# A change to a kernel

A Trainium2 kernel in Tile for eight cores. Each change is traced through the code before it is run; then its result is given, and at the end why.

## The inputs

From the reference program:

~~~python
D_MODEL = 1024
BATCH = 1
SEQ = 1024
DEPTH = 2
HEAD_DIM = 64
Q_HEADS = 8
KV_HEADS = 2
GROUP = Q_HEADS // KV_HEADS
ATTN_WIDTH = Q_HEADS * HEAD_DIM
KV_WIDTH = KV_HEADS * HEAD_DIM
WINDOW = 128
BLOCK = 128
POOL_WIDTH = D_MODEL - ATTN_WIDTH
POOL_WINDOWS = (2, 4, 8, 16)
POOL_GROUPS = len(POOL_WINDOWS)
POOL_GC = POOL_WIDTH // POOL_GROUPS
EVEN_IN = ATTN_WIDTH + 2 * KV_WIDTH + ATTN_WIDTH + POOL_WIDTH + POOL_WIDTH
EVEN_MIX = ATTN_WIDTH + POOL_WIDTH
CONV_WIDTH = D_MODEL
CONV_K = 31
ODD_IN = 3 * CONV_WIDTH
EPS = 1e-6
NEG = -1e30
N_EVEN = (DEPTH + 1) // 2
N_ODD = DEPTH // 2
DEPTH_2 = 1
N_META = 16
D_MIX = D_MODEL
D_ATTN = D_MIX // 2
N_ATTN_HEADS = D_ATTN // HEAD_DIM
D_CONV = D_MIX - D_ATTN
N_CONV_GROUPS = D_CONV // HEAD_DIM
CONV_WIDTH_2 = 3
D_FF = 4 * D_MODEL
Q_BLOCK = 128
EPS_2 = 1e-5
NEG_INF = -1e30
D_IN_PROJ = 3 * D_ATTN + N_ATTN_HEADS + 3 * D_CONV
_drawn_inputs = setup_float32
def setup_float32(seed=0):
    out = dict(first_inputs(seed))
    for name, value in second_inputs(seed + 1).items():
        if name != "x":
            out[name + "_2"] = value
    return out
def setup_float32(seed=0):
    import zlib
    import numpy as np
    out = dict(_drawn_inputs(seed))
    spreads = {}
    factors = {'a_sinks': 3.003,
     'c_ln_b': 3.596,
     'norm_mix_g_2': 3.249,
     'out_norm_g_2': 40.784,
     'norm_mlp_g_2': 12.432,
     'final_norm_g_2': 19.163}
    for name, (base, spread) in spreads.items():
        noise = np.random.default_rng([zlib.crc32(name.encode()), seed]).standard_normal(out[name].shape)
        drawn = base * np.exp(spread * noise) if base else spread * noise
        out[name] = __import__('jax').numpy.asarray(drawn.astype(out[name].dtype))
    for name, factor in factors.items():
        out[name] = (out[name] * factor).astype(out[name].dtype)
    return out
def setup_inputs():
    return {k: jnp.asarray(v).astype(jnp.bfloat16) for k, v in setup_float32(0).items()}
~~~

## The kernel

This version passes the check below.

~~~python
from contextlib import ExitStack
import numpy as np
import ml_dtypes
from concourse import mybir
import concourse.bass as bass
BF = mybir.dt.bfloat16
F32 = mybir.dt.float32
AF = mybir.ActivationFunctionType
OP = mybir.AluOpType
AX = mybir.AxisListType
PE = mybir.EngineType.PE
SP = mybir.EngineType.SP
G8 = [list(range(8))]
NEG = -1e30
def input_shard_spec():
    return {}
def _consts():
    bf = ml_dtypes.bfloat16
    ident = np.eye(128, dtype=np.float32)
    q = np.arange(128)[:, None]
    j = np.arange(256)[None, :]
    dist = q + 128 - j
    base = np.where((dist >= 0) & (dist < 128), -dist, NEG).astype(np.float32)
    base0 = np.where(j < 128, NEG, base)
    tri = np.where(np.arange(128)[None, :] <= q, 0.0, NEG)
    blk = (np.arange(128)[:, None] // 64 == np.arange(128)[None, :] // 64) / 64.0
    i4 = (np.arange(128)[:, None] % 32 == np.arange(32)[None, :])
    le = (np.arange(128)[:, None] <= np.arange(128)[None, :])
    last = np.repeat((np.arange(128) == 127)[:, None], 128, axis=1)
    m9 = np.zeros((128, 1040))
    for b in range(9):
        m9[b, b * 128:(b + 1) * 128] = 1.0
    fixed = np.concatenate([ident, tri, blk, i4, le, last, m9], axis=1).astype(bf)
    percore = np.stack([base0] + [base] * 7).astype(bf)
    row = np.zeros((8, 4 * 128 + 2), dtype=np.float32)
    for c in range(8):
        t = c * 128 + np.arange(128)
        for g, w in enumerate((2, 4, 8, 16)):
            row[c, g * 128:(g + 1) * 128] = 1.0 / np.minimum(t + 1, w)
        row[c, 512] = 1.0 if c > 0 else 0.0
        row[c, 513] = 0.0 if c > 0 else 1.0
    return fixed, percore, row
def kernel(tc, ins, outs):
    nc = tc.nc
    pid = nc.partition_id()
    fixed_np, percore_np, row_np = _consts()
    fixed_d = nc.inline_tensor(fixed_np, name="fixed_tab")
    percore_d = nc.inline_tensor(percore_np, name="percore_tab")
    row_d = nc.inline_tensor(row_np, name="row_tab")
    with tc.sbuf_pool(name="wts", bufs=9) as wp, \
         tc.sbuf_pool(name="cst", bufs=1) as cp, \
         tc.sbuf_pool(name="keep", bufs=1) as keep_, ExitStack() as phase, \
         tc.psum_pool(name="ps", bufs=2) as pp, \
         tc.manual_schedule(engines={PE, SP}):
        cur = {}
        def after(d, p):
            tc.add_manual_dep(d.ins, p.ins.name, mybir.DependencyInfo(mybir.DependencyClass.NoSync, mybir.DependencyReason.DATA))
        pool_pow = []
        def chain(d, p):
            tc.add_manual_dep(d.ins, p.ins.name, mybir.DependencyInfo(mybir.DependencyClass.Sync, mybir.DependencyReason.DATA))
        def new_phase(name):
            phase.close()
            cur["p"] = phase.enter_context(tc.sbuf_pool(name=name, bufs=1, reuse_waits="tile"))
        new_phase("early")
        def act(shape, dt, name, bufs=1, tag=None):
            return cur["p"].tile(shape, dt, name=name, tag=tag or name, bufs=bufs)
        def keep(shape, dt, name, bufs=1, tag=None):
            return keep_.tile(shape, dt, name=name, tag=tag or name, bufs=bufs)
        def big(dt=F32, shape=None):
            return pp.tile(shape or [128, 1024], dt, name="big", tag="big", bufs=2)
        def mm(dt=F32, shape=None):
            return pp.tile(shape or [128, 512], dt, name="mm", tag="mm", bufs=2)
        def tp(shape=None, dt=BF):
            return pp.tile(shape or [128, 8, 128], dt, name="tp", tag="tp", bufs=2)
        last_w = []
        def wload(src, width=512, kt=8):
            t = wp.tile([128, kt, width], BF, name="w", tag="w")
            d = nc.sync.dma_start(out=t[:], in_=src)
            if len(last_w) >= 3:
                chain(d, last_w[-3])
            if hold:
                chain(d, hold.pop())
            last_w.append(d)
            return t
        hold = []
        def colchunk(name, c0, n=512):
            src = ins[name][0].rearrange("(k p) n -> p k n", p=128)
            return wload(src[:, :, c0:c0 + n], n)
        x_prev = cp.tile([128, 1024], BF, name="x_prev")
        x_own = cp.tile([128, 1024], BF, name="x_own")
        xin = ins["x"][0]
        nc.sync.dma_start(out=x_own[:], in_=xin[bass.ds(pid * 128, 128), :])
        pp_ = (pid + 7) % 8
        nc.sync.dma_start(out=x_prev[:], in_=xin[bass.ds(pp_ * 128, 128), :])
        fixed = cp.tile([128, 1712], BF, name="fixed")
        nc.scalar.dma_start(out=fixed[:, 0:416], in_=fixed_d[:, 0:416])
        ident = fixed[:, 0:128]
        tri = fixed[:, 128:256]
        blk1 = fixed[:, 256:384]
        i4 = fixed[:, 384:416]
        le_b = fixed[:, 416:544]
        last_b = fixed[:, 544:672]
        m9 = fixed[0:9, 672:1712]
        gb4 = cp.tile([128, 4, 1024], BF, name="gb4")
        def gload(i, src):
            nc.sync.dma_start(out=gb4[:, i], in_=src.partition_broadcast(128).rearrange("p o n -> p (o n)"))
        gload(0, ins["pre_norm"][0:1, :])
        w_kv = colchunk("a_w_in", 512, 256)
        dwv = cp.tile([124, 2, 128], BF, name="dwv")
        nc.scalar.dma_start(out=dwv[:], in_=ins["c_dw_w"][0].rearrange("t o (k p) -> (t o k) p", p=128).rearrange("(b r) p -> r b p", b=2))
        base = cp.tile([128, 256], BF, name="base")
        nc.scalar.dma_start(out=base[:], in_=percore_d[bass.ds(pid, 1)].rearrange("o p n -> (o p) n"))
        sinks = cp.tile([128, 8], BF, name="sinks")
        nc.scalar.dma_start(out=sinks[:], in_=ins["a_sinks"][0:1, :].partition_broadcast(128).rearrange("p o n -> p (o n)"))
        w_q = colchunk("a_w_in", 0)
        rowt = cp.tile([128, 514], F32, name="rowt")
        nc.sync.dma_start(out=rowt[:], in_=row_d[bass.ds(pid, 1), :].partition_broadcast(128).rearrange("p o n -> p (o n)"))
        flag = rowt[:, 512:513]
        nflag = rowt[:, 513:514]
        w_ga = colchunk("a_w_in", 768)
        w_u = colchunk("a_w_in", 1280)
        poolw = cp.tile([128, 4, 128], BF, name="poolw")
        nc.sync.dma_start(out=poolw[:], in_=ins["b_pool_w"][0].rearrange("g c d -> c g d"))
        vec = cp.tile([64, 128], BF, name="vec")
        r = 0
        off = {}
        def vrow(name, apx, n):
            nonlocal r
            off[name] = r
            nc.sync.dma_start(out=vec[r:r + n, :], in_=apx)
            r += n
        vrow("psc", ins["b_pool_scale"][0].rearrange("(k p) -> k p", p=128), 4)
        vrow("dwb", ins["c_dw_b"][0].rearrange("(k p) -> k p", p=128), 8)
        vrow("lng", ins["c_ln_g"][0].rearrange("(k p) -> k p", p=128), 8)
        vrow("lnb", ins["c_ln_b"][0].rearrange("(k p) -> k p", p=128), 8)
        vrow("ong", ins["out_norm_g_2"][0].rearrange("(k p) -> k p", p=128), 8)
        vrow("cw2", ins["conv_w_2"][0].rearrange("t (k p) -> (t k) p", p=128), 12)
        nvec = r
        w_gb = colchunk("a_w_in", 1792)
        gpost = cp.tile([128, 2, 1024], BF, name="gpost")
        nc.sync.dma_start(out=gpost[:], in_=ins["post_norm"][:, :].partition_broadcast(128))
        w_o = [colchunk("ab_w_out", 0), colchunk("ab_w_out", 512)]
        gload(1, ins["pre_norm"][1:2, :])
        w2src = ins["w_in_2"][0].rearrange("(k p) n -> p k n", p=128)
        meta = cp.tile([16, 1024], BF, name="meta")
        bf8 = cp.tile([128, 8], BF, name="bf8")
        bfm = cp.tile([16, 1], BF, name="bfm")
        nc.sync.dma_start(out=fixed[:, 416:1712], in_=fixed_d[:, 416:1712])
        wf = cp.tile([128, 8, 8], BF, name="wf")
        wkm = cp.tile([128, 8, 64], BF, name="wkm")
        wvm = cp.tile([128, 8, 64], BF, name="wvm")
        wfm = cp.tile([128, 8, 1], BF, name="wfm")
        gfin = cp.tile([128, 1024], BF, name="gfin")
        def late_loads():
            nc.sync.dma_start(out=bf8[:], in_=ins["b_f_2"][0:1, :].partition_broadcast(128).rearrange("p o n -> p (o n)"))
            nc.sync.dma_start(out=bfm[:], in_=ins["b_f_2"][0:1, bass.ds(pid, 1)].partition_broadcast(16).rearrange("p o n -> p (o n)"))
            nc.sync.dma_start(out=meta[:], in_=ins["meta_tokens_2"][:, :])
            gload(2, ins["norm_mix_g_2"][:, :])
            nc.sync.dma_start(out=wf[:], in_=w2src[:, :, 1536:1544])
            nc.sync.dma_start(out=wkm[:], in_=w2src[:, :, bass.ds(pid * 64 + 512, 64)])
            nc.sync.dma_start(out=wvm[:], in_=w2src[:, :, bass.ds(pid * 64 + 1024, 64)])
            nc.sync.dma_start(out=wfm[:], in_=w2src[:, :, bass.ds(pid + 1536, 1)])
            gload(3, ins["norm_mlp_g_2"][:, :])
            nc.sync.dma_start(out=gfin[:], in_=ins["final_norm_g_2"].rearrange("(o n) -> o n", o=1).partition_broadcast(128).rearrange("p o n -> p (o n)"))
        def pv(name, n):
            return vt[:, off[name]:off[name] + n]
        slid = cp.tile([128, 8, 128], BF, name="slid")
        for h in range(8):
            nc.vector.tensor_scalar(slid[:, h, :], ident, float(2.0 ** -(h + 1)), None, op0=OP.mult)
        ones = cp.tile([128, 128], BF, name="ones")
        nc.vector.memset(ones[:], 1.0)
        nsink = cp.tile([128, 8], F32, name="nsink")
        nc.vector.tensor_scalar(nsink[:], sinks[:], -1.0, None, op0=OP.mult)
        def bc(apx, n):
            return apx.unsqueeze(2).to_broadcast([apx.shape[0], apx.shape[1], n])
        mhalf = cp.tile([128, 1], F32, name="mhalf")
        nc.vector.memset(mhalf[:], -0.5)
        epst = cp.tile([128, 2], F32, name="epst")
        nc.vector.memset(epst[:, 0:1], 1e-5)
        nc.vector.memset(epst[:, 1:2], 64e-5)
        log_set = [False]
        def rsqrt(out, v, eps):
            n, w = v.shape
            if log_set[0]:
                e = epst[0:n, 0:1] if eps == 1e-5 else epst[0:n, 1:2]
                nc.scalar.activation(out, v, AF.Ln, bias=e)
                nc.scalar.activation(out, out, AF.Exp, scale=-0.5)
            else:
                assert w == 1
                nc.gpsimd.tensor_scalar(out, v, eps, None, op0=OP.add)
                nc.gpsimd.tensor_tensor(out, out, mhalf[0:n, :], op=OP.pow)
        def msq(halves, n, eps, nm):
            sq = keep([128, 1024], BF, "sqj")
            ss = keep([n, 2], F32, "ss_" + nm)
            for i, hx in enumerate(halves):
                nc.scalar.activation(sq[0:n, 512 * i:512 * i + 512], hx, AF.Square, scale=1.0 / 32, accum_out=ss[:, i:i + 1])
            rs = keep([n, 1], F32, "rs_" + nm)
            nc.vector.scalar_tensor_tensor(rs[:], ss[:, 0:1], eps, ss[:, 1:2], op0=OP.add, op1=OP.add)
            if log_set[0]:
                nc.scalar.activation(rs[:], rs[:], AF.Ln)
                nc.scalar.activation(rs[:], rs[:], AF.Exp, scale=-0.5)
            else:
                pool_pow.append(nc.gpsimd.tensor_tensor(rs[:], rs[:], mhalf[0:n, :], op=OP.pow))
            return rs
        def norm_T(halves, n, eps, g, dst, nm, lo=None):
            xg = keep([128, 2, 512], F32, "xg")
            for i, hx in enumerate(halves):
                nc.vector.tensor_tensor(xg[0:n, i], hx, g[0:n, 512 * i:512 * i + 512], op=OP.mult)
            rs = msq(halves, n, eps, nm)
            xn = keep([128, 2, 512], BF, "xn")
            nc.vector.tensor_scalar(xn[0:n, 0], xg[0:n, 0], rs[:], None, op0=OP.mult)
            nc.scalar.mul(xn[0:n, 1], xg[0:n, 1], rs[:])
            srcs = [(xn, dst)]
            if lo is not None:
                xl = keep([128, 2, 512], BF, "xl")
                for i in range(2):
                    nc.vector.scalar_tensor_tensor(xl[0:n, i], xg[0:n, i], rs[:], xn[0:n, i], op0=OP.mult, op1=OP.subtract)
                srcs.append((xl, lo))
            for sx, d in srcs:
                for i in range(2):
                    t = tp([128, 4, n])
                    for k in range(4):
                        nc.tensor.transpose(t[:, k, :], sx[0:n, i, k * 128:(k + 1) * 128], ident[0:n, 0:n])
                    if i == 0:
                        nc.vector.tensor_copy(d[:, 0:4], t[:])
                    else:
                        nc.scalar.copy(d[:, 4:8], t[:])
        def halves_of(t):
            return [t[:, 0:512], t[:, 512:1024]]
        def proj_T(out, w, c0, rhs, n, m=128):
            for k in range(8):
                nc.tensor.matmul(out, w[:, k, c0:c0 + m], rhs(k), start=(k == 0), stop=(k == 7))
        dp = tp([128, 2, 124])
        for b in range(2):
            nc.tensor.transpose(dp[:, b, :], dwv[:, b, :], ident[0:124, 0:124])
        dwt = cp.tile([128, 8, 32], BF, name="dwt")
        nc.vector.memset(dwt[:], 0.0)
        nc.vector.tensor_scalar(dwt[:, :, 0:31], dp[:].rearrange("p b r -> p (b r)").rearrange("p (t k) -> p k t", k=8), 0.5, None, op0=OP.mult)
        diag_ops = []
        diagT = act([128, 8, 32, 32], BF, "diagT")
        for c in range(8):
            d = nc.gpsimd.tensor_tensor(diagT[:, c], i4.unsqueeze(1).to_broadcast([128, 32, 32]), dwt[:, c].unsqueeze(2).to_broadcast([128, 32, 32]), op=OP.mult)
            diag_ops.append(d)
        identf = cp.tile([128, 128], F32, name="identf")
        nc.gpsimd.tensor_copy(identf[:], ident)
        onesf = cp.tile([128, 128], F32, name="onesf")
        nc.gpsimd.memset(onesf[:], 1.0)
        xnT = act([128, 8, 256], BF, "xnT")
        norm_T(halves_of(x_own), 128, 1e-6, gb4[:, 0], xnT[:, :, 128:256], "o")
        norm_T(halves_of(x_prev), 128, 1e-6, gb4[:, 0], xnT[:, :, 0:128], "p")
        for d in diag_ops:
            after(d, pool_pow[-1])
        def xo(k):
            return xnT[:, k, 128:256]
        ps = mm(shape=[128, 256])
        proj_T(ps[:], w_kv, 0, lambda k: xnT[:, k, :], 256)
        kT = act([128, 2, 256], BF, "kT")
        for kv in range(2):
            nc.scalar.copy(kT[0:64, kv, :], ps[64 * kv:64 * kv + 64, :])
            nc.vector.tensor_copy(kT[64:128, kv, :], ps[64 * kv:64 * kv + 64, :])
        ps = mm(shape=[128, 2, 128])
        for b in range(2):
            for k in range(8):
                nc.tensor.matmul(ps[:, b, :], xnT[:, k, b * 128:(b + 1) * 128], w_kv[:, k, 128:256],
                                 start=(k == 0), stop=(k == 7))
        v0 = act([128, 2, 128], BF, "v0")
        nc.vector.tensor_copy(v0[:], ps[:])
        ps = mm(shape=[128, 4, 128])
        for g in range(4):
            proj_T(ps[:, g, :], w_q, g * 128, xo, 128)
        qT = act([128, 4, 128], BF, "qT")
        nc.scalar.mul(qT[:], ps[:], 0.125)
        P = act([128, 8, 256], F32, "P")
        Pb16 = act([128, 8, 256], BF, "Pb16")
        nmx = act([128, 8], F32, "nmx")
        rmax = act([128, 8], F32, "rmax")
        ssum = act([128, 8], F32, "ssum")
        sc = []
        for half in range(2):
            s4 = big(shape=[128, 2, 2, 256])
            sc.append(s4)
            for pr in range(2):
                for e in range(2):
                    h = half * 4 + pr * 2 + e
                    sl = slice(64 * (h % 2), 64 * (h % 2) + 64)
                    o = s4[:, e, pr, :]
                    nc.tensor.matmul(o, qT[sl, h // 2, :], kT[sl, h // 4, :], start=True, stop=False)
                    nc.tensor.matmul(o, slid[:, h, :], base[:], start=False, stop=True)
            hs = slice(half * 4, half * 4 + 4)
            nc.vector.tensor_reduce(rmax[:, hs].rearrange("p (c b) -> p b c", b=2), s4[:], AX.X, OP.max)
            nc.vector.scalar_tensor_tensor(nmx[:, hs], rmax[:, hs], -1.0, nsink[:, hs], op0=OP.mult, op1=OP.min)
            for e in range(4):
                h = half * 4 + e
                nc.scalar.activation(P[:, h, :], s4[:, e % 2, e // 2, :], AF.Exp, bias=nmx[:, h:h + 1], accum_out=ssum[:, h:h + 1])
        ps = mm(shape=[128, 4, 128])
        for g in range(4):
            proj_T(ps[:, g, :], w_ga, g * 128, xo, 128)
        gsil = act([128, 4, 4, 128], F32, "gsil")
        tga = gsil[:, 0]
        nc.scalar.activation(tga, ps[:], AF.Tanh, scale=0.5)
        sga = gsil[:, 1]
        nc.vector.scalar_tensor_tensor(sga, tga, 1.0, ps[:], op0=OP.add, op1=OP.mult)
        uT = act([128, 4, 144], F32, "uT")
        for gp in range(2):
            ps = mm(shape=[128, 2, 144])
            for g in range(2):
                for k in range(8):
                    nc.tensor.matmul(ps[:, g, :], w_u[:, k, (gp * 2 + g) * 128:(gp * 2 + g + 1) * 128],
                                     xnT[:, k, 112:256], start=(k == 0), stop=(k == 7))
            nc.scalar.copy(uT[:, gp * 2:gp * 2 + 2, 16:144], ps[:, :, 16:144])
            nc.vector.tensor_scalar(uT[:, gp * 2:gp * 2 + 2, 0:16], ps[:, :, 0:16], flag, None, op0=OP.mult)
        ps = mm(shape=[128, 4, 128])
        for g in range(4):
            proj_T(ps[:, g, :], w_gb, g * 128, xo, 128)
        tgb = gsil[:, 2]
        nc.scalar.activation(tgb, ps[:], AF.Tanh, scale=0.5)
        sgb = gsil[:, 3]
        nc.vector.scalar_tensor_tensor(sgb, tgb, 1.0, ps[:], op0=OP.add, op1=OP.mult)
        esk = act([128, 8], F32, "esk")
        nc.vector.tensor_tensor(esk[:], nmx[:], nsink[:], op=OP.subtract)
        nc.scalar.activation(esk[:], esk[:], AF.Exp)
        den = act([128, 8], F32, "den")
        nc.vector.tensor_tensor(den[:], ssum[:], esk[:], op=OP.add)
        nc.vector.reciprocal(den[:], den[:])
        PT = act([128, 8, 2, 128], BF, "PT")
        for h in range(8):
            nc.vector.tensor_scalar(Pb16[:, h, :], P[:, h, :], den[:, h:h + 1], 0.5, op0=OP.mult, op1=OP.mult)
        yT = act([128, 8, 128], BF, "yT")
        for half in range(2):
            t = tp([128, 4, 2, 128])
            for e in range(4):
                for b in range(2):
                    nc.tensor.transpose(t[:, e, b, :], Pb16[:, half * 4 + e, b * 128:(b + 1) * 128], ident)
            if half == 0:
                nc.vector.tensor_copy(PT[:, 0:4], t[:])
            else:
                nc.scalar.copy(PT[:, 4:8], t[:])
        ps = mm(shape=[128, 4, 128])
        for h in range(8):
            for b in range(2):
                nc.tensor.matmul(ps[64 * (h % 2):64 * (h % 2) + 64, h // 2, :], v0[:, b, 64 * (h // 4):64 * (h // 4) + 64],
                                 PT[:, h, b, :], start=(b == 0), stop=(b == 1))
        nc.vector.tensor_tensor(yT[:, 0:4, :], ps[:], sga, op=OP.mult)
        vp = tp([128, nvec])
        nc.tensor.transpose(vp[:], vec[0:nvec, :], ident[0:nvec, 0:nvec])
        vt = cp.tile([128, nvec], F32, name="vt")
        nc.vector.tensor_copy(vt[:], vp[:])
        psc_h = cp.tile([128, 4], F32, name="psc_h")
        nc.vector.tensor_scalar(psc_h[:], pv("psc", 4), 0.5, None, op0=OP.mult)
        lnt = cp.tile([128, 2, 8], F32, name="lnt")
        nc.vector.tensor_scalar(lnt[:, 0], pv("lng", 8), 0.5, None, op0=OP.mult)
        nc.vector.tensor_scalar(lnt[:, 1], pv("lnb", 8), 0.5, None, op0=OP.mult)
        s2 = act([128, 4, 144], F32, "s2")
        s4_ = act([128, 4, 144], F32, "s4_")
        s8 = act([128, 4, 144], F32, "s8")
        pm = act([128, 4, 128], F32, "pm")
        pb = act([128, 4, 128], BF, "pb")
        gp = nc.gpsimd
        gp.tensor_tensor(s2[:, :, 1:144], uT[:, :, 1:144], uT[:, :, 0:143], op=OP.add)
        gp.tensor_tensor(s4_[:, 1:4, 3:144], s2[:, 1:4, 3:144], s2[:, 1:4, 1:142], op=OP.add)
        gp.tensor_tensor(s8[:, 2:4, 7:144], s4_[:, 2:4, 7:144], s4_[:, 2:4, 3:140], op=OP.add)
        rw = rowt[:, 0:512].rearrange("p (g t) -> p g t", g=4)
        gp.tensor_tensor(pm[:, 3, :], s8[:, 3, 16:144], s8[:, 3, 8:136], op=OP.add)
        gp.tensor_tensor(pm[:, 3, :], pm[:, 3, :], rw[:, 3, :], op=OP.mult)
        gp.tensor_tensor(pm[:, 0, :], s2[:, 0, 16:144], rw[:, 0, :], op=OP.mult)
        gp.tensor_tensor(pm[:, 1, :], s4_[:, 1, 16:144], rw[:, 1, :], op=OP.mult)
        gp.tensor_tensor(pm[:, 2, :], s8[:, 2, 16:144], rw[:, 2, :], op=OP.mult)
        nc.vector.tensor_tensor(pb[:], pm[:], uT[:, :, 16:144], op=OP.subtract)
        ps = mm(shape=[128, 4, 128])
        for g in range(4):
            nc.tensor.matmul(ps[:, g, :], poolw[:, g, :], pb[:, g, :], start=True, stop=True)
        for g in range(4):
            nc.vector.scalar_tensor_tensor(yT[:, 4 + g, :], ps[:, g, :], psc_h[:, g:g + 1], sgb[:, g, :], op0=OP.mult, op1=OP.mult)
        def out_proj(lhs, ws, order=tuple(range(8))):
            o = [mm(), mm()]
            for n in range(2):
                for i, k in enumerate(order):
                    nc.tensor.matmul(o[n][:], lhs[:, k, :], ws[n][:, k, :], start=(i == 0), stop=(i == 7))
            return o
        def post_res(o, xres, layer, nm):
            tmp = keep([128, 2, 512], F32, "xg")
            for i in range(2):
                nc.vector.tensor_tensor(tmp[:, i], o[i][:], gpost[:, layer, 512 * i:512 * i + 512], op=OP.mult)
            rs = msq([o[0][:], o[1][:]], 128, 1e-6, nm)
            xn_ = keep([128, 1024], F32, "xr_" + nm)
            for i in range(2):
                sl = slice(512 * i, 512 * i + 512)
                nc.vector.scalar_tensor_tensor(xn_[:, sl], tmp[:, i], rs[:], xres[:, sl], op0=OP.mult, op1=OP.add)
            return xn_
        o = out_proj(yT, w_o)
        w_c = {}
        for n in ("a0", "b0", "a1", "b1", "g0", "g1"):
            w_c[n] = colchunk("c_w_in", {"a": 0, "b": 1024, "g": 2048}[n[0]] + 512 * int(n[1]))
        late_loads()
        w_co = [colchunk("c_w_out", 0), colchunk("c_w_out", 512)]
        x1 = post_res(o, x_own[:], 0, "l0")
        hT = act([128, 8, 128], BF, "hT")
        norm_T(halves_of(x1), 128, 1e-6, gb4[:, 1], hT[:], "h1")
        def ho(k):
            return hT[:, k, :]
        Gl = act([128, 8, 164], BF, "Gl")
        nc.gpsimd.memset(Gl[:, :, 160:164], 0.0)
        hsrc = act([128, 8, 32], BF, "hsrc")
        for j in range(2):
            ab = big(shape=[128, 2, 4, 128])
            for q in range(4):
                proj_T(ab[:, 0, q, :], w_c["a%d" % j], q * 128, ho, 128)
            for q in range(4):
                proj_T(ab[:, 1, q, :], w_c["b%d" % j], q * 128, ho, 128)
            tb = act([128, 4, 128], F32, "tb", tag=("s2", "s8")[j])
            nc.scalar.activation(tb[:], ab[:, 1], AF.Tanh, scale=0.5)
            nc.vector.scalar_tensor_tensor(Gl[:, 4 * j:4 * j + 4, 32:160], tb[:], 1.0, ab[:, 0], op0=OP.add, op1=OP.mult)
        nc.vector.tensor_copy(hsrc[:], Gl[:, :, 128:160])
        hall = act([128, 8, 8, 32], BF, "hall", tag="xnT")
        def exchange(dst, src, acq, **pat):
            with tc.collective(replica_groups=G8, shared_outs=[acq], sems=1) as cc:
                (recv,) = cc.sems
                inc = cc.remote_dma_broadcast_einops(dst, src, remote_sem=recv, **pat)
                cc.wait_inc(recv, inc, acquire=[acq])
        exchange(hall[:], hsrc[:], hall[:], repeat="R p a f -> S p R a f")
        vpid = nc.vector.partition_id()
        prevs = (vpid + 7) % 8
        hc = nc.vector.tensor_scalar(Gl[:, :, 0:32], hall[:, bass.ds(prevs, 1)].rearrange("p o a f -> p (o a) f"), flag, None, op0=OP.mult)
        tg = act([128, 8, 128], F32, "tg", tag="P")
        sg = act([128, 8, 128], F32, "sg")
        cf = act([128, 8, 128], F32, "cf")
        cfb = act([128, 8, 128], BF, "cfb", tag="PT")
        sqc = act([128, 8, 128], BF, "sqc", tag="Pb16")
        def gate(j):
            gps = mm(shape=[128, 4, 128])
            for q in range(4):
                proj_T(gps[:, q, :], w_c["g%d" % j], q * 128, ho, 128)
            sl = slice(4 * j, 4 * j + 4)
            nc.scalar.activation(tg[:, sl], gps[:], AF.Tanh, scale=0.5)
            nc.vector.scalar_tensor_tensor(sg[:, sl], tg[:, sl], 1.0, gps[:], op0=OP.add, op1=OP.mult)
        def conv1(cs):
            z = act([128, 4, 3, 131], BF, "z%d" % cs[0], tag="gsil" if cs[0] == 3 else "xnT")
            zp = [big(shape=[128, 2, 512]) for _ in range(2)]
            for ci, c in enumerate(cs):
                for kk in range(8):
                    for g in range(4):
                        sl = slice(32 * g, 32 * g + 32)
                        nc.tensor.matmul(zp[g // 2][:, g % 2, ci * 131:ci * 131 + 131],
                                         diagT[sl, c, 4 * kk:4 * kk + 4, :].rearrange("p j m -> p (j m)"),
                                         Gl[sl, c, 2 + 4 * kk:133 + 4 * kk], start=(kk == 0), stop=(kk == 7))
            n = len(cs) * 131
            for h in range(2):
                src = zp[h][:, :, 0:n]
                dst = z[:, 2 * h:2 * h + 2].rearrange("p g c s -> p g (c s)")[:, :, 0:n]
                if h == 0:
                    nc.vector.tensor_copy(dst, src)
                else:
                    nc.scalar.copy(dst, src)
            return z
        cps = {}
        def conv2(cs, z):
            for ci, c in enumerate(cs):
                if c % 4 == 0:
                    cps[c // 4] = tp([128, 4, 128], F32)
                o_ = cps[c // 4]
                for j in range(4):
                    for g in range(4):
                        nc.tensor.matmul(o_[32 * g:32 * g + 32, c % 4, :], ident[:, 32 * j:32 * j + 32],
                                         z[:, g, ci, j:j + 128], start=(j == 0), stop=(j == 3))
                nc.scalar.activation(cf[:, c, :], o_[:, c % 4, :], AF.Identity, bias=pv("dwb", 8)[:, c:c + 1])
                if c % 4 == 3:
                    sl = slice(c - 3, c + 1)
                    nc.vector.tensor_copy(cfb[:, sl], cf[:, sl])
                    nc.vector.tensor_tensor(sqc[:, sl], cf[:, sl], cf[:, sl], op=OP.mult)
        gate(0)
        z0 = conv1((0, 1, 2))
        gate(1)
        z1 = conv1((3, 4, 5))
        conv2((0, 1, 2), z0)
        z2 = conv1((6, 7))
        conv2((3, 4, 5), z1)
        conv2((6, 7), z2)
        st = big(shape=[128, 2, 512])
        for c in range(8):
            nc.tensor.matmul(st[:, 0, 0:1], cfb[:, c, :], ones[:, 0:1], start=(c == 0), stop=(c == 7))
        for c in range(8):
            nc.tensor.matmul(st[:, 1, 0:1], sqc[:, c, :], ones[:, 0:1], start=(c == 0), stop=(c == 7))
        mu = act([128, 1], F32, "mu")
        nc.vector.tensor_scalar(mu[:], st[:, 0, 0:1], 1.0 / 1024, None, op0=OP.mult)
        mu2 = act([128, 1], F32, "mu2")
        nc.vector.tensor_tensor(mu2[:], mu[:], mu[:], op=OP.mult)
        var = act([128, 1], F32, "var")
        nc.vector.scalar_tensor_tensor(var[:], st[:, 1, 0:1], 1.0 / 1024, mu2[:], op0=OP.mult, op1=OP.subtract)
        nc.vector.tensor_scalar(var[:], var[:], 0.0, None, op0=OP.max)
        rl = act([128, 1], F32, "rl")
        rsqrt(rl[:], var[:], 1e-6)
        dg = act([128, 2, 128], F32, "dg")
        nc.vector.tensor_scalar(dg[:, 0], identf[:], rl[:], None, op0=OP.mult)
        nc.vector.tensor_scalar(dg[:, 1], identf[:], rl[:], mu[:], op0=OP.mult, op1=OP.mult)
        bps_ = mm(shape=[128, 2, 128])
        nc.tensor.matmul(bps_[:].rearrange("p a t -> p (a t)"), onesf[:], dg[:].rearrange("p a t -> p (a t)"), start=True, stop=True)
        def bcm(apx):
            return apx.unsqueeze(1).to_broadcast([128, 8, 128])
        ee = act([128, 8, 128], F32, "ee", tag="P")
        wt = act([128, 2, 8, 128], F32, "wt", tag="gsil")
        wz = wt[:, 0]
        tn = wt[:, 1]
        y1T = act([128, 8, 128], BF, "y1T")
        for h in range(2):
            hs = slice(4 * h, 4 * h + 4)
            nc.vector.tensor_tensor(ee[:, hs], cf[:, hs], bps_[:, 0].unsqueeze(1).to_broadcast([128, 4, 128]), op=OP.mult)
            nc.vector.tensor_tensor(ee[:, hs], ee[:, hs], bps_[:, 1].unsqueeze(1).to_broadcast([128, 4, 128]), op=OP.subtract)
        for h in range(2):
            hs = slice(4 * h, 4 * h + 4)
            for c in range(4 * h, 4 * h + 4):
                if c % 4 < 2:
                    nc.scalar.activation(wz[:, c, :], ee[:, c, :], AF.Identity, bias=lnt[:, 1, c:c + 1], scale=lnt[:, 0, c:c + 1])
                else:
                    nc.vector.tensor_scalar(wz[:, c, :], ee[:, c, :], lnt[:, 0, c:c + 1], lnt[:, 1, c:c + 1], op0=OP.mult, op1=OP.add)
            tanh_last = nc.scalar.activation(tn[:, hs], wz[:, hs], AF.Tanh)
            nc.gpsimd.tensor_tensor(wz[:, hs], wz[:, hs], sg[:, hs], op=OP.mult)
            nc.vector.scalar_tensor_tensor(y1T[:, hs], tn[:, hs], 1.0, wz[:, hs], op0=OP.add, op1=OP.mult)
        o = out_proj(y1T, w_co)
        w_2 = {}
        for n, c0 in (("k", 512), ("q", 0), ("v", 1024), ("cg", 2056), ("u", 2568), ("bg", 1544)):
            if n == "k":
                hold.append(hc)
            w_2[n] = colchunk("w_in_2", c0)
        w_o2 = [colchunk("w_out_2", 0), colchunk("w_out_2", 512)]
        pre_set = nc.scalar.preload_act_table_set("natural_log_exp_and_others")
        tc.add_manual_dep(pre_set.ins, tanh_last.ins.name, mybir.DependencyInfo(mybir.DependencyClass.NoSync, mybir.DependencyReason.DATA))
        new_phase("late")
        h2 = act([128, 8, 144], BF, "h2")
        norm_T(halves_of(meta), 16, 1e-5, gb4[:, 2], h2[:, :, 0:16], "m")
        kA = act([128, 1040], BF, "kA")
        qA = act([128, 1024], BF, "qA")
        kB = act([65, 1040], BF, "kB")
        qB = act([65, 1024], BF, "qB")
        kX = act([128, 1040], BF, "kX")
        qX = act([128, 1024], BF, "qX")
        nc.vector.memset(kA[64:128, :], 0.0)
        nc.vector.memset(qA[64:128, :], 0.0)
        nc.vector.memset(qA[64:73, :], 1.0)
        nc.vector.memset(qA[96:105, :], 1.0)
        nc.vector.memset(kB[64:65, :], 1.0)
        mk = mm(shape=[128, 512])
        for k in range(8):
            nc.tensor.matmul(mk[0:64, 0:16], wkm[:, k, :], h2[:, k, 0:16], start=(k == 0), stop=(k == 7))
        for k in range(8):
            nc.tensor.matmul(mk[0:16, 64:128], h2[:, k, 0:16], wvm[:, k, :], start=(k == 0), stop=(k == 7))
        for k in range(8):
            nc.tensor.matmul(mk[0:16, 128:129], h2[:, k, 0:16], wfm[:, k, :], start=(k == 0), stop=(k == 7))
        nc.vector.tensor_copy(kX[0:64, 1024:1040], mk[0:64, 0:16])
        nc.vector.tensor_tensor(kX[64:128, 1024:1040], mk[0:64, 0:16], kX[0:64, 1024:1040], op=OP.subtract)
        nc.vector.tensor_copy(kA[0:64, 1024:1040], mk[0:64, 0:16])
        nc.vector.tensor_copy(kB[0:64, 1024:1040], mk[0:64, 0:16])
        vm = act([16, 66], BF, "vm")
        nc.vector.memset(vm[:, 64:66], 1.0)
        nc.vector.tensor_copy(vm[:, 0:64], mk[0:16, 64:128])
        fz = act([128, 9], F32, "fz")
        nc.vector.memset(fz[:], 0.0)
        nc.vector.tensor_tensor(fz[0:16, 8:9], mk[0:16, 128:129], bfm[:], op=OP.add)
        lef = cp.tile([128, 128], F32, name="lef")
        nc.gpsimd.tensor_copy(lef[:], le_b)
        lastf = cp.tile([128, 128], F32, name="lastf")
        nc.gpsimd.tensor_copy(lastf[:], last_b)
        x2 = post_res(o, x1[:], 1, "l1")
        log_set[0] = True
        h2l = act([128, 8, 128], BF, "h2l")
        norm_T(halves_of(x2), 128, 1e-5, gb4[:, 2], h2[:, :, 16:144], "h2", lo=h2l)
        def h2o(k):
            return h2[:, k, 16:144]
        ks = act([128, 8, 128], BF, "ks")
        qs = act([128, 8, 128], BF, "qs")
        kh = act([128, 4, 128], BF, "kh")
        vs = act([128, 8, 66], BF, "vs")
        nc.gpsimd.memset(vs[:, :, 64:66], 1.0)
        kl = act([128, 4, 128], F32, "kl")
        for n, dst, sc_, hi, lo in (("k", ks, 1.0, 0, 64), ("q", qs, 0.125, 64, 0)):
            ps = mm(shape=[128, 4, 128])
            for q in range(4):
                for k in range(8):
                    nc.tensor.matmul(ps[:, q, :], w_2[n][:, k, q * 128:(q + 1) * 128], h2o(k), start=(k == 0), stop=False)
                for k in range(8):
                    nc.tensor.matmul(ps[:, q, :], w_2[n][:, k, q * 128:(q + 1) * 128], h2l[:, k, :], start=False, stop=(k == 7))
            nc.scalar.mul(kh[:], ps[:], sc_)
            nc.vector.scalar_tensor_tensor(kl[:], ps[:], sc_, kh[:], op0=OP.mult, op1=OP.subtract)
            for par in range(2):
                e1, e2 = (nc.vector.tensor_copy, nc.scalar.copy) if par == 0 else (nc.gpsimd.tensor_copy, nc.vector.tensor_copy)
                e1(dst[hi:hi + 64, par::2, :], kh[64 * par:64 * par + 64])
                e2(dst[lo:lo + 64, par::2, :], kl[64 * par:64 * par + 64])
        fp = tp([128, 8], F32)
        for k in range(8):
            nc.tensor.matmul(fp[:], h2o(k), wf[:, k, :], start=(k == 0), stop=(k == 7))
        ps = mm()
        for k in range(8):
            nc.tensor.matmul(ps[:], h2o(k), w_2["v"][:, k, :], start=(k == 0), stop=(k == 7))
        nc.vector.tensor_tensor(fz[:, 0:8], fp[:], bf8[:], op=OP.add)
        la = act([128, 9], F32, "la")
        nc.scalar.activation(la[:], fz[:], AF.Abs)
        nc.scalar.activation(la[:], la[:], AF.Exp, scale=-1.0)
        nc.scalar.activation(la[:], la[:], AF.Ln, bias=1.0)
        lf = act([128, 9], F32, "lf")
        nc.vector.scalar_tensor_tensor(lf[:], fz[:], 0.0, la[:], op0=OP.min, op1=OP.subtract)
        nc.scalar.copy(vs[:, :, 0:64], ps[:].rearrange("p (h d) -> p h d", h=8))
        clp = tp([128, 9], F32)
        nc.tensor.matmul(clp[:, 0:8], lef[:], lf[:, 0:8], start=True, stop=True)
        nc.tensor.matmul(clp[0:16, 8:9], lef[0:16, 0:16], lf[0:16, 8:9], start=True, stop=True)
        cs = act([128, 8, 1], F32, "cs")
        nc.vector.tensor_copy(cs[:], clp[:, 0:8].unsqueeze(2))
        cm = act([128, 1], F32, "cm")
        nc.vector.memset(cm[:], 0.0)
        nc.vector.tensor_copy(cm[0:16, :], clp[0:16, 8:9])
        kr = kX[:, 0:1024].rearrange("p (r t) -> p r t", r=8)
        qr = qX[:].rearrange("p (r t) -> p r t", r=8)
        vr = act([128, 8, 66], BF, "vr")
        cr = act([128, 8, 1], F32, "cr")
        with tc.collective(replica_groups=G8, shared_outs=[kr, qr, vr[:], cr[:]], sems=1) as cc:
            (recv,) = cc.sems
            tot = cc.remote_dma_broadcast_einops(kr, ks[:], remote_sem=recv, rearrange="R d S t -> S d R t")
            tot += cc.remote_dma_broadcast_einops(qr, qs[:], remote_sem=recv, rearrange="R d S t -> S d R t")
            tot += cc.remote_dma_broadcast_einops(vr[:], vs[:], remote_sem=recv, rearrange="R p S d -> S p R d")
            tot += cc.remote_dma_broadcast_einops(cr[:], cs[:], remote_sem=recv, rearrange="R p S a -> S p R a")
            cc.wait_inc(recv, tot, acquire=[kr, qr, vr[:], cr[:]])
        Cc = act([128, 4, 130], F32, "Cc")
        cgs = act([128, 4, 130], F32, "cgs")
        for hf in range(2):
            cu = big(shape=[128, 2, 512])
            for i, n in enumerate(("cg", "u")):
                for q in range(2):
                    proj_T(cu[:, i, q * 130:q * 130 + 130], w_2[n], (hf * 2 + q) * 128, lambda k: h2[:, k, 14:144], 130)
            nc.scalar.copy(cgs[:, 2 * hf:2 * hf + 2, :], cu[:, 0, 0:260].rearrange("p (a t) -> p a t", a=2))
            nc.vector.tensor_tensor(Cc[:, 2 * hf:2 * hf + 2, :], cgs[:, 2 * hf:2 * hf + 2, :],
                                    cu[:, 1, 0:260].rearrange("p (a t) -> p a t", a=2), op=OP.mult)
        csrc = act([128, 4, 2], F32, "csrc")
        nc.vector.tensor_copy(csrc[:], Cc[:, :, 128:130])
        call = act([128, 8, 4, 2], F32, "call")
        exchange(call[:], csrc[:], call[:], repeat="R p a f -> S p R a f")
        hl = act([128, 4, 2], F32, "hl")
        nc.vector.tensor_scalar(hl[:], Cc[:, :, 0:2], nflag, None, op0=OP.mult)
        cc_done = nc.vector.scalar_tensor_tensor(Cc[:, :, 0:2], call[:, bass.ds(prevs, 1)].rearrange("p o a f -> p (o a) f"), flag, hl[:], op0=OP.mult, op1=OP.add)
        hold.append(cc_done)
        w_f1 = [colchunk("w_ff1_2", 512 * i) for i in range(8)]
        f2 = ins["w_ff2_2"][0].rearrange("(k p) n -> p k n", p=128)
        w_f2 = [[wload(f2[:, 8 * i:8 * i + 8, 512 * n:512 * n + 512]) for i in range(4)] for n in range(2)]
        bps = mm(shape=[128, 4, 128])
        for q in range(4):
            proj_T(bps[:, q, :], w_2["bg"], q * 128, h2o, 128)
        bgs = act([128, 4, 128], F32, "bgs", tag="kl")
        nc.scalar.copy(bgs[:], bps[:])
        a2a_done = nc.vector.tensor_copy(kA[0:64, 0:1024], kX[0:64, 0:1024])
        nc.scalar.copy(qA[0:64, :], qX[64:128, :])
        tot_p = tp([128, 9], F32)
        nc.tensor.matmul(tot_p[:, 1:9], lastf[:], cr[:].rearrange("p r a -> p (r a)"), start=True, stop=True)
        ones9 = act([128, 9], F32, "ones9")
        nc.vector.memset(ones9[:], 1.0)
        nc.tensor.matmul(tot_p[:, 0:1], onesf[0:16, :], lf[0:16, 8:9], start=True, stop=True)
        tot_s = act([128, 9], F32, "tot_s")
        nc.vector.tensor_copy(tot_s[:], tot_p[:])
        offs = act([128, 9], F32, "offs")
        nc.vector.tensor_tensor_scan(offs[:], ones9[:], tot_s[:], 0.0, op0=OP.mult, op1=OP.add)
        negc = act([128, 9], F32, "negc")
        nc.vector.scalar_tensor_tensor(negc[:, 0:8], cr[:].rearrange("p r a -> p (r a)"), -1.0, offs[:, 0:8], op0=OP.mult, op1=OP.subtract)
        nc.vector.tensor_scalar(negc[:, 8:9], cm[:], -1.0, None, op0=OP.mult)
        ctp = tp([9, 128], F32)
        nc.tensor.matmul(ctp[:], negc[:], identf[:], start=True, stop=True)
        chi = act([9, 128], BF, "chi")
        nc.vector.tensor_copy(chi[:], ctp[:])
        clo = act([9, 128], BF, "clo")
        nc.vector.tensor_tensor(clo[:], ctp[:], chi[:], op=OP.subtract)
        for r0, cx in ((64, chi), (96, clo)):
            nc.vector.tensor_tensor(kA[r0:r0 + 9, 0:1024].rearrange("p (b t) -> p b t", b=8), m9[:, 0:1024].rearrange("p (b t) -> p b t", b=8),
                                    cx[:].unsqueeze(1).to_broadcast([9, 8, 128]), op=OP.mult)
            nc.vector.tensor_tensor(kA[r0:r0 + 9, 1024:1040], m9[:, 1024:1040], cx[:, 0:16], op=OP.mult)
        nc.gpsimd.tensor_copy(kB[0:64, 0:1024], kX[0:64, 0:1024])
        nc.scalar.copy(qB[0:64, :], qX[64:128, :])
        nm2 = act([128, 8, 2], F32, "nm2")
        nmb = act([128, 8], BF, "nmb")
        v1 = vr
        def rowmax(i):
            n = (i + 1) * 128
            q_ = qA[0:105, i * 128:(i + 1) * 128]
            qx = qX[:, i * 128:(i + 1) * 128]
            s = big()
            sm_ = mm(shape=[128, 16]) if i == 7 else None
            for c0 in range(0, n, 512):
                c1 = min(n, c0 + 512)
                last = c1 == n
                nc.tensor.matmul(s[:, c0:c1], q_, kA[0:105, c0:c1], start=True, stop=False)
                nc.tensor.matmul(s[:, c0:c1], qx, kX[:, c0:c1], start=False, stop=not last)
                if last:
                    nc.tensor.matmul(s[:, n - 128:n], ident, tri, start=False, stop=True)
            mt = sm_[:] if i == 7 else s[:, n:n + 16]
            nc.tensor.matmul(mt, q_, kA[0:105, 1024:1040], start=True, stop=False)
            nc.tensor.matmul(mt, qx, kX[:, 1024:1040], start=False, stop=True)
            if i < 7:
                nc.vector.tensor_reduce(nmb[:, i:i + 1], s[:, 0:n + 16], AX.X, OP.max, negate=True)
            else:
                nc.vector.tensor_reduce(nm2[:, i, 0:1], s[:, 0:n], AX.X, OP.max, negate=True)
                nc.vector.tensor_reduce(nm2[:, i, 1:2], mt, AX.X, OP.max, negate=True)
                nc.vector.tensor_tensor(nmb[:, i:i + 1], nm2[:, i, 0:1], nm2[:, i, 1:2], op=OP.min)
        def maxrow(hf):
            t = tp([1, 512], F32)
            for e in range(4):
                i = 4 * hf + e
                nc.tensor.matmul(t[:, e * 128:(e + 1) * 128], nmb[:, i:i + 1], ident, start=True, stop=True)
            nc.scalar.copy(qB[64:65, 512 * hf:512 * hf + 512], t[:])
        pts = {}
        pts_all = act([128, 9, 512], BF, "pts")
        def probs(hf):
            for b in list(range(4 * hf + 4)) + [8]:
                q0 = 512 * hf if b == 8 else max(512 * hf, 128 * b)
                q1 = 512 * hf + 512
                m = 16 if b == 8 else 128
                kc = slice(128 * b, 128 * b + m)
                s = (mm if b % 2 else big)(shape=[128, 512])
                o_ = s[0:m, 0:q1 - q0]
                diag = b < 8 and b >= 4 * hf
                nc.tensor.matmul(o_, kB[:, kc], qB[:, q0:q1], start=True, stop=False)
                nc.tensor.matmul(o_, kX[:, kc], qX[:, q0:q1], start=False, stop=not diag)
                if diag:
                    nc.tensor.matmul(s[:, 0:128], tri, ident, start=False, stop=True)
                pt = pts_all[:, b]
                nc.scalar.activation(pt[0:m, q0 - 512 * hf:512], o_, AF.Exp, bias=negc[0:m, b:b + 1])
                pts[hf, b] = pt
        pvt = {}
        def pv_(hf):
            pvt[hf] = tp([128, 4, 66], F32)
            for e in range(4):
                i = 4 * hf + e
                oo = pvt[hf][:, e, :]
                qs_ = slice(128 * e, 128 * e + 128)
                for b in range(i + 1):
                    nc.tensor.matmul(oo, pts[hf, b][:, qs_], v1[:, b, :], start=(b == 0), stop=False)
                nc.tensor.matmul(oo, pts[hf, 8][0:16, qs_], vm[:], start=False, stop=True)
        yn = act([128, 8, 64], BF, "yn")
        def finish(hf):
            sl = slice(4 * hf, 4 * hf + 4)
            y_ = pvt[hf][:, :, 0:64]
            sq_ = act([128, 4, 64], F32, "sq2", bufs=2)
            nc.scalar.activation(sq_[:], y_, AF.Square)
            dn = act([128, 4], F32, "dn", bufs=2)
            nc.vector.tensor_copy(dn[:], pvt[hf][:, :, 64])
            nc.vector.scalar_tensor_tensor(dn[:], dn[:], 64e-5, dn[:], op0=OP.mult, op1=OP.mult)
            s_ = act([128, 4], F32, "s2h", bufs=2)
            nc.vector.tensor_reduce(s_[:], sq_[:], AX.X, OP.add)
            nc.vector.tensor_tensor(s_[:], s_[:], dn[:], op=OP.add)
            nc.scalar.activation(s_[:], s_[:], AF.Ln)
            nc.scalar.activation(s_[:], s_[:], AF.Exp, scale=-0.5)
            nc.vector.tensor_tensor(yn[:, sl, :], y_, bc(s_[:], 64), op=OP.mult)
        for i in range(6):
            rowmax(i)
        maxrow(0)
        rowmax(6)
        rowmax(7)
        probs(0)
        maxrow(1)
        pv_(0)
        finish(0)
        probs(1)
        pv_(1)
        finish(1)
        yr = act([128, 8, 64], BF, "yr")
        exchange(yr[:], yn[:], yr[:], rearrange="R p S d -> S p R d")
        cv = act([128, 4, 128], F32, "cv")
        cwv = pv("cw2", 12)
        for q in range(4):
            nc.vector.tensor_scalar(cv[:, q, :], Cc[:, q, 0:128], cwv[:, q:q + 1], None, op0=OP.mult)
            nc.vector.scalar_tensor_tensor(cv[:, q, :], Cc[:, q, 1:129], cwv[:, 4 + q:5 + q], cv[:, q, :], op0=OP.mult, op1=OP.add)
            nc.vector.scalar_tensor_tensor(cv[:, q, :], Cc[:, q, 2:130], cwv[:, 8 + q:9 + q], cv[:, q, :], op0=OP.mult, op1=OP.add)
        yc = act([128, 4, 128], F32, "yc")
        nc.vector.tensor_tensor(yc[:], cv[:], bgs[:], op=OP.mult)
        ysq = act([128, 4, 128], BF, "ysq")
        nc.vector.tensor_tensor(ysq[:], yc[:], yc[:], op=OP.mult)
        y2T = act([128, 8, 128], BF, "y2T")
        sps = mm()
        nc.tensor.matmul(sps[:], blk1, ysq[:].rearrange("p a t -> p (a t)"), start=True, stop=True)
        rc = act([128, 512], F32, "rc")
        rsqrt(rc[:], sps[:], 1e-5)
        og = pv("ong", 8)
        og8 = act([128, 4], F32, "og8")
        nc.vector.tensor_scalar(og8[:], og[:, 0:4], 8.0, None, op0=OP.mult)
        for q in range(4):
            nc.vector.scalar_tensor_tensor(y2T[:, 4 + q, :], yc[:, q, :], og[:, 4 + q:5 + q], rc[:, q * 128:(q + 1) * 128], op0=OP.mult, op1=OP.mult)
        t = tp([128, 4, 128])
        yrf = yr[:].rearrange("p h d -> p (h d)")
        for q in range(4):
            nc.tensor.transpose(t[:, q, :], yrf[:, q * 128:(q + 1) * 128], ident)
        nc.vector.tensor_tensor(y2T[:, 0:4, :], t[:], bc(og8[:], 128), op=OP.mult)
        o = out_proj(y2T, w_o2, (4, 5, 6, 7, 0, 1, 2, 3))
        x3 = act([128, 1024], F32, "x3")
        for i in range(2):
            sl = slice(512 * i, 512 * i + 512)
            nc.vector.tensor_tensor(x3[:, sl], o[i][:], x2[:, sl], op=OP.add)
        h3 = act([128, 8, 128], BF, "h3")
        norm_T(halves_of(x3), 128, 1e-5, gb4[:, 3], h3[:], "h3")
        aT = act([128, 32, 128], BF, "aT", tag="yall")
        for i in range(8):
            ps = mm(shape=[128, 4, 128])
            for q in range(4):
                proj_T(ps[:, q, :], w_f1[i], q * 128, lambda k: h3[:, k, :], 128)
            rl_ = act([128, 4, 128], F32, "rl_", bufs=2)
            nc.scalar.activation(rl_[:], ps[:], AF.Relu)
            nc.vector.tensor_tensor(aT[:, 4 * i:4 * i + 4, :], rl_[:], rl_[:], op=OP.mult)
        x4g = act([128, 2, 1024], F32, "x4g", tag="pts")
        x4 = x4g[:, 0]
        xg4 = x4g[:, 1].rearrange("p (n f) -> p n f", n=2)
        for n in range(2):
            o = mm()
            for k in range(32):
                nc.tensor.matmul(o[:], aT[:, k, :], w_f2[n][k // 8][:, k % 8, :], start=(k == 0), stop=(k == 31))
            sl = slice(512 * n, 512 * n + 512)
            nc.vector.tensor_tensor(x4[:, sl], o[:], x3[:, sl], op=OP.add)
            nc.vector.tensor_tensor(xg4[:, n], x4[:, sl], gfin[:, sl], op=OP.mult)
        rs = msq(halves_of(x4), 128, 1e-5, "fin")
        yo = act([128, 1024], BF, "yo")
        nc.vector.tensor_scalar(yo[:, 0:512], xg4[:, 0], rs[:], None, op0=OP.mult)
        nc.scalar.mul(yo[:, 512:1024], xg4[:, 1], rs[:])
        yall = act([128, 8, 1024], BF, "yall")
        exchange(yall[:], yo[:], yall[:], repeat="R p f -> S p R f")
        nc.sync.dma_start(out=outs[0][0].rearrange("(r p) f -> p r f", p=128), in_=yall[:])
~~~

## The check

Each version is built for the chip and then run in the instruction-level simulator with its race detector on. The run must end, and the outputs must be finite and agree with the reference within bounds. A version can fail by a data race, a semaphore race, a deadlock, NaN or inf, wrong values, a read of memory that it has not written, or a refusal by the build. The simulator fills memory that was never written with NaN and refuses most reads of bytes that still belong to an earlier tile. Tile gives a tile its slot at its first write; tiles of one tag take their slots in the order in which the code first writes them, while other ready work may be reordered; a deadlock over slots is found when the kernel is built.

## Change 1, to the kernel above

~~~diff
--- before.py
+++ after.py
@@ -3,6 +3,7 @@
 import ml_dtypes
 from concourse import mybir
 import concourse.bass as bass
+from concourse.libnrt import PhysicalAddress, get_dma_mask_from_physical, logical_to_physical_core_id
 BF = mybir.dt.bfloat16
 F32 = mybir.dt.float32
 AF = mybir.ActivationFunctionType
@@ -525,6 +526,7 @@
         pre_set = nc.scalar.preload_act_table_set("natural_log_exp_and_others")
         tc.add_manual_dep(pre_set.ins, tanh_last.ins.name, mybir.DependencyInfo(mybir.DependencyClass.NoSync, mybir.DependencyReason.DATA))
         new_phase("late")
+        log_set[0] = True
         h2 = act([128, 8, 144], BF, "h2")
         norm_T(halves_of(meta), 16, 1e-5, gb4[:, 2], h2[:, :, 0:16], "m")
         kA = act([128, 1040], BF, "kA")
@@ -533,11 +535,11 @@
         qB = act([65, 1024], BF, "qB")
         kX = act([128, 1040], BF, "kX")
         qX = act([128, 1024], BF, "qX")
-        nc.vector.memset(kA[64:128, :], 0.0)
-        nc.vector.memset(qA[64:128, :], 0.0)
-        nc.vector.memset(qA[64:73, :], 1.0)
-        nc.vector.memset(qA[96:105, :], 1.0)
-        nc.vector.memset(kB[64:65, :], 1.0)
+        nc.gpsimd.memset(kA[64:128, :], 0.0)
+        nc.gpsimd.memset(qA[64:128, :], 0.0)
+        nc.gpsimd.memset(qA[64:73, :], 1.0)
+        nc.gpsimd.memset(qA[96:105, :], 1.0)
+        nc.gpsimd.memset(kB[64:65, :], 1.0)
         mk = mm(shape=[128, 512])
         for k in range(8):
             nc.tensor.matmul(mk[0:64, 0:16], wkm[:, k, :], h2[:, k, 0:16], start=(k == 0), stop=(k == 7))
@@ -560,7 +562,6 @@
         lastf = cp.tile([128, 128], F32, name="lastf")
         nc.gpsimd.tensor_copy(lastf[:], last_b)
         x2 = post_res(o, x1[:], 1, "l1")
-        log_set[0] = True
         h2l = act([128, 8, 128], BF, "h2l")
         norm_T(halves_of(x2), 128, 1e-5, gb4[:, 2], h2[:, :, 16:144], "h2", lo=h2l)
         def h2o(k):
@@ -633,7 +634,9 @@
         exchange(call[:], csrc[:], call[:], repeat="R p a f -> S p R a f")
         hl = act([128, 4, 2], F32, "hl")
         nc.vector.tensor_scalar(hl[:], Cc[:, :, 0:2], nflag, None, op0=OP.mult)
-        cc_done = nc.vector.scalar_tensor_tensor(Cc[:, :, 0:2], call[:, bass.ds(prevs, 1)].rearrange("p o a f -> p (o a) f"), flag, hl[:], op0=OP.mult, op1=OP.add)
+        call2 = act([128, 8, 4, 2], F32, "call2")
+        cc_done = nc.gpsimd.tensor_copy(call2[:], call[:])
+        nc.vector.scalar_tensor_tensor(Cc[:, :, 0:2], call[:, bass.ds(prevs, 1)].rearrange("p o a f -> p (o a) f"), flag, hl[:], op0=OP.mult, op1=OP.add)
         hold.append(cc_done)
         w_f1 = [colchunk("w_ff1_2", 512 * i) for i in range(8)]
         f2 = ins["w_ff2_2"][0].rearrange("(k p) n -> p k n", p=128)
@@ -812,5 +815,16 @@
         nc.vector.tensor_scalar(yo[:, 0:512], xg4[:, 0], rs[:], None, op0=OP.mult)
         nc.scalar.mul(yo[:, 512:1024], xg4[:, 1], rs[:])
         yall = act([128, 8, 1024], BF, "yall")
-        exchange(yall[:], yo[:], yall[:], repeat="R p f -> S p R f")
-        nc.sync.dma_start(out=outs[0][0].rearrange("(r p) f -> p r f", p=128), in_=yall[:])
+        with tc.collective(replica_groups=G8, shared_outs=[yall[:]], sems=1) as cc:
+            (recv,) = cc.sems
+            for arm in tc.SwitchCoreId([mybir.EngineType.Pool], n=256):
+                rank = arm.logical % 8
+                root = arm.logical - rank
+                phys = [logical_to_physical_core_id(root + r_, arm.node_id_4, trn_type="TRN2") for r_ in range(8)]
+                to = PhysicalAddress.from_phys(phys[0])
+                masks = [get_dma_mask_from_physical(p_, phys[0]) for p_ in phys]
+                cc.remote_dma(yall[:, rank], yo[:], remote_sem=recv, pid=to.pnc, routing_id=to.rid, dma_engine_mask=masks[rank])
+                if rank == 0:
+                    cc.wait_inc(recv, sum(m_.bit_count() for m_ in masks), acquire=[yall[:]])
+        with tc.If(pid == 0):
+            nc.sync.dma_start(out=outs[0][0].rearrange("(r p) f -> p r f", p=128), in_=yall[:])
~~~

### Trace

1. Hunks in order.
 - Imports: `PhysicalAddress`, `get_dma_mask_from_physical` and `logical_to_physical_core_id` are added.
 - `log_set[0] = True` moves from after `post_res(o, x1[:], 1, "l1")` to just after `new_phase("late")`. It touches tiles `rs_m` and `rs_l1`.
 - Five memsets on `kA`, `qA` and `kB` move from `nc.vector` to `nc.gpsimd`.
 - A new tile `call2` [128,8,4,2] F32 is written by a `nc.gpsimd.tensor_copy`. `cc_done` becomes that copy, and the read-modify of `Cc[:, :, 0:2]` loses the name.
 - The last `exchange` becomes a gather into rank 0, written by hand with one semaphore and a switch on the core id. The output DMA goes under `tc.If(pid == 0)`.

2. The flag. Is any caller between the old and new place affected wrongly? Two `msq` calls lie between: "m" with n=16 and "l1" with n=128. Each runs `scalar_tensor_tensor(rs, ss0, eps, ss1, add, add)`, then `activation(rs, rs, AF.Ln)` and `activation(rs, rs, AF.Exp, scale=-0.5)`. The result is exp(-0.5·ln(v)) = v^-0.5, with eps already inside v. `rsqrt` is called for `rl` before the flag is set, so it still takes the Pool branch, where `assert w == 1` holds. `pool_pow[-1]` was used much earlier. Nothing is left unset.

3. Accuracy of that change. The Trainium skill (ScalarE: Activation LUTs) puts measured `exp` error at 165 ULP at most, about 2e-5 relative, and Ln and Exp share one table set. This is a single scale per token row ahead of bf16 rounding, and the same pair already serves "h2". If the meta norm is placed among the Tanh work on ScalarE, more table switches follow; a load before each activation that needs one keeps that a cost only. No value moves far.

4. The memsets. Are the operands legal for GpSimd? All are SBUF and bf16, starting at partitions 64 and 96, with 64, 9 or 1 partitions; no PSUM operand appears. Order: `qA[64:128]` gets 0.0, then `qA[64:73]` and `qA[96:105]` get 1.0. Consecutive Pool instructions do not synchronise the cores, but partitions 64..72 belong to core 4 in both instructions and 96..104 to core 6 in both. Each core takes its own share in order, and Tile tracks the write-after-write besides. The 1.0 survives.

5. Later accesses to those tiles. `kA[64:73]` and `kA[96:105]` are overwritten by VectorE from `chi` and `clo`. `qB[64:65]` is written by `maxrow`, and `kB[64:65]` stays 1.0. The matmul reads `kA[0:105]`: rows 73..95 still hold the memset zeros. Each is a tracked cross-engine dependency, so Tile places the semaphores.

6. Could the moved first writes close a slot cycle? The tiles of "late" lie over "early" bytes with `reuse_waits="tile"`. The memsets wait for the early users of their own bytes, such as the `conv1` matmuls that read `diagT`. Those depend only on earlier code, never on a Pool instruction behind the memsets. The order of first writes by tag is unchanged, each of these tags having one tile. No cycle appears.

7. Space, since `call2` adds 256 bytes; in bytes per partition, padded to 32.
 - "wts": 9·8192 = 73728.
 - "cst": about 35840, the larger items being `gb4` 8192, `gpost` 4096, `fixed` 3424 and `rowt` 2080.
 - "keep": `sqj` 2048, `xg` 4096, `xn` and `xl` 4096, the two `xr_` 8192, and 18 small tiles 576, giving 19008.
 - "late" before the change: `h2` and the six k/q tiles 14688; through `hl` 30944; through `nmb` 31808; `pts` 9216 gives 41024; through `og8` 54496; `x3` 4096 and `h3` 2048 give 60640; `yall` 16384 gives 77024; `rl_` 4096 and `yo` 2048 give 83168.
 - Sum 211744; with `call2` 212000. About 208 KiB is about 212,800, so about 800 bytes remain.
 The space suffices, narrowly.

8. `call2`. Its input `call` is acquired by `exchange`, and every one of its eight slots is written by the broadcast before the wait completes. The copy is SBUF to SBUF, F32. `call2` has no reader, which is harmless. The VectorE update of `Cc` still reads `call[:, bass.ds(prevs, 1)]` and `hl`, in the same form.

9. `cc_done` feeds `hold`, and the first `w_f1` load on SP does `chain(d, hold.pop())`, a Sync edge to the Pool copy. Can Pool be stuck behind that load? Pool work depending on `w_f1` is the final gather only, which comes much later through `yo`. Other Pool work, such as the `kB` copy, needs `kX` and not the load. The edge is satisfiable.

10. The gather, first trip. For arm.logical 0: rank 0, root 0, `phys` for cores 0..7, target `phys[0]`. It issues `yall[:, 0]` from `yo`, then `wait_inc(recv, sum of eight bit counts)`. Middle trip, arm.logical 5: rank 5, root 0, it writes `yall[:, 5]` on core 0 with `masks[5]`, and no wait. Last, arm 255: rank 7, root 248. Slices are [128,1024] on both sides, 2048 bytes per partition, and the eight ranks cover disjoint slices of 16384 bytes.

11. Does the count agree with the increments? Sender r uses `masks[r]`; the receiver sums the bits of the same eight masks. If each engine in a mask posts one increment, the sum is reached only when all eight transfers are complete, the self-send included. No other increment meets `recv`, which is this collective's own semaphore. The body of `remote_dma` is not printed; its unit of increment cannot be read here.

12. May a sender write `yall` on core 0 while `aT` (same tag) is still read there? `shared_outs=[yall[:]]` declares the buffer, as in the former exchange, and the collective's readiness covers it. Core 0's `yo` depends on all `aT` matmuls, but another core's does not, so only that readiness protects it. The declaration is unchanged in form.

13. The reader. On core 0 the wait sits on Pool with `acquire=[yall[:]]`, and the SP DMA reads `yall` afterwards through a tracked dependency. On cores 1..7 no wait occurs and `tc.If(pid == 0)` skips the read, so unwritten slots of their `yall` are never read.

14. Cores 1..7 no longer write their `outs`. Whether the check takes the result from core 0 or from all cores is not printed. If all were compared, never-written bytes would appear as NaN. Each core holding the same full result before the change makes a core-0 comparison plausible.

15. Weighing. Hunks two to four close on code lines. The riskiest new access is the remote write into `yall[:, rank]`, closed by the `cc.wait_inc` over the same masks under `acquire=[yall[:]]`. What remains open is the unprinted builder handling of switch arms with a wait in only some of them, and which cores' outputs are compared. No printed line shows a fault, so the forecast is a pass, with NaN from unwritten outputs the main alternative.

Verdict before the run: it passes the check (chance of passing: 70 in 100).

### Result

The version passed the check.

## Why change 1 passed

A near version read memory that it had not written, or went out of bounds:

~~~text
concourse.bass_interp.WorkerFailure: Worker process crashed during simulation: 2 (exit code 1), 3 (exit code 1), 4 (exit code 1), 5 (exit code 1), 6 (exit code 1), 7 (exit code 1), 8 (exit code 1)
Worker 2 raised RuntimeError: Attempt to read data for sbuf tensor yall_2543 (id: 228) accessed memory that's potentially conflicting with
- sg_789 (line 67, id: 99)
- cf_790 (line 67, id: 100)
- mu_1293 (line 67, 
~~~

From that version to this one:

~~~diff
--- before.py
+++ after.py
@@ -827,3 +827,4 @@
                 if rank == 0:
                     cc.wait_inc(recv, sum(m_.bit_count() for m_ in masks), acquire=[yall[:]])
-        nc.sync.dma_start(out=outs[0][0].rearrange("(r p) f -> p r f", p=128), in_=yall[:])
+        with tc.If(pid == 0):
+            nc.sync.dma_start(out=outs[0][0].rearrange("(r p) f -> p r f", p=128), in_=yall[:])
~~~

The gather sends every rank's slice to one core: `to = PhysicalAddress.from_phys(phys[0])` and `cc.remote_dma(yall[:, rank], yo[:], ...)`. Only core 0's `yall` is filled, and only the arm with `if rank == 0:` announces a count. The removed `exchange(yall[:], yo[:], yall[:], ...)` had filled it on all eight cores.

The riskiest access is therefore the output DMA's read of `yall`. `with tc.If(pid == 0):` keeps it off the other seven cores.

The near version differs only by that line. Its workers 2 to 8 crash; the error printed is worker 2's, `Attempt to read data for sbuf tensor yall_2543`, over bytes that may conflict with `sg_789`, `cf_790` and `mu_1293`. Those are seven workers; worker 1, likely core 0, is not listed. There `yall` was unwritten and its bytes still belonged to earlier tiles. The rule comes from the check's statement and the message.

On core 0, `cc.wait_inc(recv, sum(...), acquire=[yall[:]])` is only a declaration. It makes the later DMA read of `yall` wait for the count, and a read after the join waits for the largest count over the arms. The eight senders use the same eight masks that the sum counts, and their slices of `yall` are disjoint.

The trace in hindsight. The forecast was right. Step 13 decided it, through the `tc.If(pid == 0)` guard.

Step 13, "the wait sits on Pool", is false: the default `wait_inc` executes nothing, and the DMA that reads `yall` waits.

Step 4, "96..104 to core 6 in both", is false, and "core 4" likewise. Counted from each start partition, 64..72 is core 0 in both memsets, but 96..104 is core 2 in `qA[64:128]` and core 0 in `qA[96:105]`. Order there rests on a semaphore Tile must place; the chip is not run.

The byte total in step 7 recounts to 212000. The result settles step 14 (the other cores' outputs are not needed) and step 15's arms. Steps 11 and 12 rested on unprinted builder code.

To carry over. When a broadcast to all cores becomes a gather into one, check that every read of the destination runs only on the core that receives it, and that the count it waits for sums the same masks the senders use.
